# A change to a kernel

A Trainium2 kernel in raw Bass for eight cores. Each change is traced through the code before it is run; then its result is given, and at the end why.

## The inputs

From the reference program:

~~~python
D_MODEL = 1024
BATCH = 1
SEQ = 1024
DEPTH = 1
HG_HEADS = 4
HG_DK = 128
HG_DV = 128
HG_W = HG_HEADS * HG_DK
HG_VW = HG_HEADS * HG_DV
HG_CHUNK = 64
SB_HEADS = 8
SB_DH = 64
SB_W = SB_HEADS * SB_DH
DA_HEADS = 4
DA_DH = 64
DA_DV = 2 * DA_DH
DA_QK = DA_HEADS * 2 * DA_DH
DA_W = DA_HEADS * DA_DV
REL_BUCKETS = 32
REL_MAX_DIST = 128
D_FF = 2816
CONV_W = 3
Q_BLOCK = 128
N_BRANCH = 3
RMS_EPS = 1e-6
IN_SPLITS = (HG_W, HG_W, HG_VW, HG_VW,
             SB_W, SB_W, SB_W,
             DA_QK, DA_QK, DA_W,
             N_BRANCH * D_MODEL)
IN_WIDTH = sum(IN_SPLITS)
kernel_name = 'hybrid_hgrn2_stickbreak_diffattn_block'
_drawn_inputs = setup_inputs
def setup_inputs(seed: int = 0) -> dict:
    key = jax.random.key(seed)
    ks = jax.random.split(key, 18)
    def nrm(k, shape, scale):
        return jax.random.normal(k, shape, jnp.float32) * scale
    ff2 = 2 * D_FF
    return {
        'x': nrm(ks[0], (BATCH, SEQ, D_MODEL), 1.0),
        'attn_norm_w': 1.0 + nrm(ks[1], (DEPTH, D_MODEL), 0.05),
        'w_in': nrm(ks[2], (DEPTH, D_MODEL, IN_WIDTH), D_MODEL ** -0.5),
        'hgrn_lower_bounds': nrm(ks[3], (DEPTH, HG_W), 0.5),
        'hgrn_onorm_w': 1.0 + nrm(ks[4], (DEPTH, HG_DV), 0.05),
        'w_hgrn_out': nrm(ks[5], (DEPTH, HG_VW, D_MODEL), HG_VW ** -0.5),
        'w_sb_out': nrm(ks[6], (DEPTH, SB_W, D_MODEL), SB_W ** -0.5),
        'diff_lambda': nrm(ks[7], (DEPTH, 4, DA_DH), 0.1),
        'diff_onorm_w': 1.0 + nrm(ks[8], (DEPTH, DA_DV), 0.05),
        'w_diff_out': nrm(ks[9], (DEPTH, DA_W, D_MODEL), DA_W ** -0.5),
        'rel_bias': nrm(ks[10], (REL_BUCKETS, DA_HEADS), 0.5),
        'w_out': nrm(ks[11], (DEPTH, D_MODEL, D_MODEL), D_MODEL ** -0.5),
        'ffn_norm_w': 1.0 + nrm(ks[12], (DEPTH, D_MODEL), 0.05),
        'w_up': nrm(ks[13], (DEPTH, D_MODEL, ff2), D_MODEL ** -0.5),
        'conv_w': nrm(ks[14], (DEPTH, CONV_W, ff2), CONV_W ** -0.5),
        'conv_b': nrm(ks[15], (DEPTH, ff2), 0.01),
        'w_down': nrm(ks[16], (DEPTH, D_FF, D_MODEL), D_FF ** -0.5),
        'final_norm_w': 1.0 + nrm(ks[17], (D_MODEL,), 0.05),
    }
def setup_inputs(seed=0):
    import zlib
    import numpy as np
    out = dict(_drawn_inputs(seed))
    spreads = {}
    factors = {'hgrn_onorm_w': 3.697, 'conv_b': 8.0, 'diff_onorm_w': 3.813, 'ffn_norm_w': 3.15}
    for name, (base, spread) in spreads.items():
        noise = np.random.default_rng([zlib.crc32(name.encode()), seed]).standard_normal(out[name].shape)
        drawn = base * np.exp(spread * noise) if base else spread * noise
        out[name] = __import__('jax').numpy.asarray(drawn.astype(out[name].dtype))
    for name, factor in factors.items():
        out[name] = (out[name] * factor).astype(out[name].dtype)
    return out
~~~

## The kernel

This version passes the check below. Parts that the changes do not touch are left out, as marked.

~~~python
from contextlib import ExitStack
import math
import numpy as np
import concourse.bass as bass
from concourse import mybir
F32 = mybir.dt.float32
F32R = mybir.dt.float32r
I32 = mybir.dt.int32
ALU = mybir.AluOpType
ACT = mybir.ActivationFunctionType
AX = mybir.AxisListType
CORES = 8
P = 128
S = 1024
D = 1024
KT = D // P
HALF = 512
NT = S // P
HALO = 2
HALO_ROWS = 32
NQ = P + HALO
OWN = slice(HALO, NQ)
HEADS = 4
DH = 64
BT = 512 // P
LEVELS = 7
STEPS = LEVELS + 1
FT = 2816 // P
DOWN_LAG = 3
EPS = 1e-6
NEG = -1e30
CAUSAL = 3 * NEG
EXP_CAP = 40.0
QK_SCALE = DH ** -0.5
HG_SCALE = P ** -0.5
LAM_INIT = 0.8 - 0.6 * math.exp(0.0)
BUCKETS, MAX_DIST = 32, 128
# ... lines 38 to 45 left out
OWN_FIRST, OWN_BETWEEN = 4, 3
X_SLOT = (0, 1, 2, 3, 4, 2, 3, 0)
NORMS = (2, 3, 0, 4, 1, 5, 6, 7)
PAST = S - P
ASC = S + 1
DESC = 2 * P - 1
ROW = ASC + DESC
HG, SB, DA = range(3)
LEFT, RIGHT, BOTH = range(3)
W_IN = {"hq": 0, "hf": 4, "hv": 8, "hg": 12, "sq": 16, "sk": 20, "sv": 24, "dq": 28, "dk": 32, "dv": 36, "gate": 40}
SLOTS, LATE_SLOTS = 4, 3
RAW_SLOTS, W_RAW, K_RAW, V_RAW, A_RAW = 9, 8, 8, 1, 4
BANKS = 4
# ... lines 59 to 76 left out
    for kind, args in mlp_sequence():
# ... lines 78 to 80 left out
AT = {u: n for n, u in enumerate(UNITS)}
def own_after(q):
    units = [(kind, u) for kind in "QG" for u in range(4)]
    at = q - OWN_FIRST
# ... lines 85 to 97 left out
    add = lambda kind, args, unit, parts=KT: groups.append((kind, args, AT[unit], parts))
    values = lambda b, w: [add("V", (b, half, i), ("in", W_IN[w] + 2 * (half == RIGHT))) for half, i in value_order(b)]
    col = lambda w, u: ("in", W_IN[w] + u)
    for q in range(CHUNKS):
        for half in [half for half, i in value_order(HG) if i == q]:
            add("V", (HG, half, q), ("in", W_IN["hv"] + 2 * (half == RIGHT)), KT if q >= RAW_CHUNKS else 2 * KT)
        for kind, u in own_after(q):
# ... lines 105 to 133 left out
GROUPS = make_groups()
GROUP_AT = {(kind, args): g for g, (kind, args, _, _) in enumerate(GROUPS)}
def last_unit(g, part):
    kind, args, unit, parts = GROUPS[g]
    if kind == "V":
        b, half, i = args
# ... lines 140 to 142 left out
    if kind in ("F", "K"):
# ... lines 144 to 147 left out
def used_events():
    at = {AT["down", f]: ("down_ps", f + 1) for f in range(FT)}
# ... lines 150 to 153 left out
USED = used_events()
# ... lines 155 to 161 left out
LATE = SPLIT_OF[AT["down", 0]]
def before(i):
    size, first = (SLOTS, 0) if i < LATE else (LATE_SLOTS, LATE)
# ... lines 165 to 167 left out
def lo_by(i):
    return "dve" if i < SLOTS else "pool"
# ... lines 170 to 177 stand in the diff
    waiting, consumed = [], set()
    def parts_of(*names, together=1):
        out = []
        for first in range(0, len(names), together):
            block = names[first:first + together]
            counts = [1 if name[0] == "down" else GROUPS[GROUP_AT[name]][3] for name in block]
            for part, name in [(part, name) for part in range(counts[0]) for name in block]:
# ... lines 185 to 188 left out
                unit, count = (AT["down", name[1][0]], 1) if down else (GROUPS[g][2], last_unit(g, part))
# ... lines 190 to 192 left out
                at = state["split"]
# ... lines 194 to 205 left out
    def run(parts, between=()):
        between = list(between)
        for n, steps in enumerate(parts):
            while between and between[0][0] <= n:
                order.append(between.pop(0)[1])
            order.extend(steps)
        order.extend(step for _, step in between)
    def wide(steps):
        return [(at if at <= 16 else 16 + (at - 16) // 2 if at <= 112 else at - 48, step) for at, step in steps]
    values = lambda b: parts_of(*[("V", (b, half, i)) for half, i in value_order(b)])
# ... lines 216 to 223 left out
        at = lambda n, *steps: [(n, step) for step in steps]
# ... lines 225 to 265 left out
    run(values(SB), wide(
        [(3, ("hg_state", 2)), (20, ("hg_halo", 2)), (20, ("hg_turn", 3))] + levels[:1]
        + levels[1:2] + [(30, ("hg_state", 3))] + levels[2:4] + [(41, ("hg_halo", 3))] + levels[4:]))
    order.append(("sb_setup",))
# ... lines 270 to 277 stand in the diff
    da = [(4, ("da_bias",)), (5, ("da_halo", 0)), (4, ("da_halo_exp",)), (9, ("da_logits", 0, 0)), (3, ("da_halo_norm",)),
          (6, ("da_logits", 0, 1)), (4, ("da_exp", 0)), (6, ("da_halo", 1)), (10, ("da_comb", 0)), (18, ("da_turn", 0))]
# ... lines 280 to 299 left out
    run(mlp, [(len(mlp) - at, ("up_tail", 2 * FT + n)) for n, at in enumerate((3,))])
    order.append(("norm3",))
    assert not waiting
    return order
# ... lines 304 to 316 stand in the diff
    for at, step in enumerate(ORDER):
        step_at[step] = at
    group_end = {}
    for g, (_, _, unit, parts) in enumerate(GROUPS):
# ... lines 321 to 326 left out
    slot = 0
    free = []
    for count, at in ((RAW_SLOTS, lambda i: 0),
                      (W_RAW, lambda i: group_end[SPLITS[LATE - SLOTS + i // 2]]),
                      (K_RAW, lambda i: step_at["da_logits", HEADS - 1, 1]),
                      (V_RAW, lambda i: step_at["da_pv", HEADS - 1]),
                      (A_RAW, lambda i: step_at["evac", GROUP_AT["y", (DA, KT - 1)]])):
# ... lines 334 to 338 left out
        at, slot = min(free)
# ... lines 340 to 345 left out
PLACES, ISSUED_AT = make_places()
def product(eng, out, a_hi, a_lo, b_hi, b_lo, start, stop):
    eng.matmul(out, a_hi, b_hi, start=start, stop=False, skip_group_check=True)
    eng.matmul(out, a_hi, b_lo, start=False, stop=False, skip_group_check=True)
    return eng.matmul(out, a_lo, b_hi, start=False, stop=stop, skip_group_check=True)
def f32(ap):
    return ap.bitcast(F32)
def at_least(eng, sem, value):
    if value > 0:
        eng.wait_ge(sem, value)
# ... lines 356 to 359 left out
const_in rows_in sb_const_in done evacuated hi_act hi_pool lo_dve lo_pool
sq_ok sq_half sq_sum_ok xw_ok ss_ok ln_ok rstd_ok col_ps col_ln col_ok y_ok hT_hi hT_lo ones_ok own_ok own_in head_in0 head_in1 halo_in levels_in x_own_in final_in
v_hi values_out q_hi zeroed
sg_ok abs_ok exp_ok lnf_ok logf_ok tiny_ok scan_ok arg_ok hg_x krow_ps turned krow_ok
# ... lines 364 to 370 stand in the diff
c0_ok c1_ok silu_ok a_ok a_hi a_lo down_ps sq3_ok mean3_ok ln3_ok r3_ok yw3_ok y3_dve y3_act stored
"""
def program(nc, dram, out):
    with ExitStack() as outer:
# ... lines 375 to 377 left out
        bias_rows = nc.dram_tensor("bias_rows", [HEADS, ROW], F32).ap()
        def sb(ctx, name, shape, dt=F32):
            return ctx.enter_context(nc.sbuf_tensor(name, shape, dt))
# ... lines 381 to 387 left out
        ident = sb(stay, "ident", [P, P])
# ... lines 389 to 402 left out
        def filler(ctx, name, columns):
            sb(ctx, name, [P, columns])
        region_a, region_b = ExitStack(), ExitStack()
# ... lines 406 to 409 left out
        with ExitStack() as start:
# ... lines 411 to 414 left out
            hot = sb(start, "hot", [BUCKETS, ROW + HEADS])
            lam4 = sb(start, "lam4", [P, 4, DH])
        with ExitStack() as hg:
# ... lines 418 to 423 left out
            sg, later = oT[HG], oT[SB][:].rearrange("p h q -> p (h q)")
# ... lines 425 to 428 left out
            krow = sb(hg, "hg_krow", [1, P])
            levels = sb(hg, "hg_levels", [P, STEPS, P], I32)
# ... lines 431 to 447 stand in the diff
        da_q = sb(region_a, "da_q", [P, HEADS, 2, NQ], F32R)
        hq = sb(region_a, "da_hq", [P, HEADS, HALO_ROWS])
        bias = sb(region_a, "da_bias", [P, 2, S])
        bias_h = sb(region_a, "da_bias_h", [P, S])
# ... lines 452 to 461 left out
        flip = lg[:, 0, HALF:HALF + P]
        filler(region_a, "a_rest", 2 * KT * S - (2 * HEADS * NQ + HEADS * HALO_ROWS + 6 * S + NT * NQ
                                                 + NT * 8 + 3 * KT * NQ + 2 * HEADS * NQ + HEADS * P + 2 * NQ))
        filler(region_b, "v_kept", 2 * NT * 4 * P)
# ... lines 466 to 472 stand in the diff
        x2 = sb(region_b, "x2", [P, KT, NQ])
        sq2 = sb(region_b, "sq2", [P, KT, NQ])
        h2 = sb(region_b, "h2", [P, KT, NQ])
        c = sb(region_b, "c", [P, C_SLOTS, 2, P])
# ... lines 477 to 487 left out
        ps = [outer.enter_context(nc.psum_tensor(f"ps{i}", [P, 2 * HALF], F32)) for i in range(4)]
        bank = lambda b: ps[b // 2][:, (b % 2) * HALF:(b % 2 + 1) * HALF]
        T0, T1 = ps[2], ps[3]
        keys = lambda u: (k01, k23)[u // 2][:, u % 2]
        block = outer.enter_context(nc.Block())
        s = sem
        g_of = lambda kind, *args: GROUP_AT[kind, args]
# ... lines 495 to 498 left out
        xslot = lambda l: (hge[:, 0:HALF], hge[:, HALF:S], logf[:, 0:HALF])[l % 3]
        kq = logf[:, HALF:S]
# ... lines 501 to 506 stand in the diff
                if slot < count:
                    return tiles[:, slot]
                slot -= count
        def x_of(q):
            return xr[X_SLOT[q]][:]
        def x_loaded(eng, q):
            eng.wait_ge(x_in[X_SLOT[q]], 16 if q < X_SLOTS else 32)
        def raw_loaded(eng, n):
            eng.wait_ge(raw_in[n % IN_FLIGHT], 16 * (n // IN_FLIGHT + 1))
# ... lines 516 to 518 left out
        def out_wait(eng, g):
            count = sum(is_plain(n) == is_plain(g) for n in range(g + 1))
            eng.wait_ge(s["values_out" if is_plain(g) else "evacuated"], count)
        def used_wait(eng, n):
            signal, count = USED[n]
# ... lines 524 to 538 left out
        def _(sp):
# ... lines 540 to 585 left out
            for at, step in enumerate(ORDER):
# ... lines 587 to 589 left out
                elif kind == "rows":
                    sp.wait_ge(s["row_ok"], 3)
                    sp.dma_start(bias_rows, rowmask[:]).then_inc(s["rows_out"], 16)
                elif kind == "hg_gate":
                    sp.wait_ge(s["rows_out"], 16)
                    sp.wait_ge(s["hT_lo"], CHUNKS)
                    sp.dma_start(levels[:], dram["hg_levels"]).then_inc(s["levels_in"], 16)
# ... lines 597 to 609 stand in the diff
                        src = bias_rows[0, r % 2:r % 2 + PAST]
                        src = bass.AP(src.tensor, src.offset, [[ROW, HEADS], [1, PAST]])
                        sp.dma_start(bias_h[r:r + (HEADS - 1) * HALO_ROWS + 1:HALO_ROWS, P:S], src).then_inc(s["halo_in"], 16)
# ... lines 613 to 616 left out
                elif kind == "x_own":
                    sp.wait_ge(s["da_pv"], HEADS)
# ... lines 619 to 630 left out
        def _(pool):
            pool.memset(ones[:], 1.0).then_inc(s["ones_ok"], 1)
            def copy(out_ap, in_ap):
                return pool.tensor_scalar(out_ap, in_ap, 1.0, 0.0, ALU.mult, ALU.add)
# ... lines 635 to 647 left out
            for step in ORDER:
# ... lines 649 to 653 left out
                elif kind == "hg_gate":
# ... lines 655 to 659 left out
                    out_wait(pool, g_of("V", HG, RIGHT, 0))
                    copy(v_own[:], v_plain[:, 0, 0]).then_inc(s["zeroed"], 1)
                elif kind == "hg_diag":
                    pool.wait_ge(s["arg_ok"], HEADS)
# ... lines 664 to 686 stand in the diff
                    pool.memset(hq[:], 0.0)
                    pool.memset(bias_h[:, P:S], 0.0).then_inc(s["zeroed"], 1)
                    pool.memset(bias_h[:, 0:P], CAUSAL)
                elif kind == "da_bias":
                    pool.wait_ge(s["halo_in"], 16 * 5)
                    pool.tensor_tensor(bias_h[:, P:S], bias_h[:, P:S], pad[:, P:S], ALU.add).then_inc(s["pad_ok"], 1)
# ... lines 693 to 704 left out
        def _(act):
            act.preload_act_table_set(EXP_LN)
            def split_hi(n):
                if hi_by(n) == "act":
                    make_hi(act, n)
                    act.activation(ring(n, 0), raw_of(SPLITS[n]), ACT.Copy).then_inc(s["hi_act"], 1)
            def evacuate(g):
                kind, args = GROUPS[g][:2]
                ps_g = bank(g % BANKS)
                if kind == "V":
                    b, half, i = args
                    act.wait_ge(s["done"], g + 1)
# ... lines 717 to 723 stand in the diff
                        act.wait_ge(s["zeroed"], 2)
                    if b == HG and i < RAW_CHUNKS:
                        act.wait_ge(s["col_ok"], i + 1)
                        act.activation(v_plain[:, i, 0, cols], ps_g, ACT.Identity, scale=column[:, i:i + 1]).then_inc(s["values_out"], 1)
                    elif b != SB:
                        act.activation(v_plain[:, i, 0, cols], ps_g, ACT.Copy).then_inc(s["values_out"], 1)
                    else:
                        act.activation(v[:, i, 0, cols], ps_g, ACT.Copy).then_inc(s["v_hi"], 1)
# ... lines 732 to 745 stand in the diff
                    cols = slice(HALF * h, HALF * (h + 1))
                    act.wait_ge(s["done"], g + 1)
                    at_least(act, s["turned"], u)
                    act.activation(hge[:, cols], ps_g, ACT.Abs).then_inc(s["abs_ok"], 1)
                    act.wait_ge(s["abs_ok"], n + 1)
                    act.activation(hge[:, cols], hge[:, cols], ACT.Exp, scale=-1.0).then_inc(s["exp_ok"], 1)
                    act.wait_ge(s["exp_ok"], n + 1)
                    act.activation(hge[:, cols], hge[:, cols], ACT.Ln, bias=1.0).then_inc(s["lnf_ok"], 1)
                    if h == 1:
                        out_wait(act, g)
                        act.activation(f128[:, u:u + 1], logf[:, P:P + 1], ACT.Exp).then_inc(s["tiny_ok"], 1)
                        act.activation(k128[:, u:u + 1], hge[:, P:P + 1], ACT.Exp, scale=-1.0).then_inc(s["tiny_ok"], 1)
# ... lines 758 to 773 stand in the diff
                    act.wait_ge(s["zeroed"], 4)
                    act.activation(da_q[:, u, 0], ps_g[:, 0:NQ], ACT.Copy, scale=QK_SCALE)
                    for h in range(2):
                        rows = slice(DH * h, DH * (h + 1))
                        act.activation(hq[rows, u, HALO * h:HALO * (h + 1)], ps_g[rows, 0:HALO], ACT.Copy,
                                       scale=QK_SCALE).then_inc(s["q_hi"], 1)
                elif kind == "out":
                    d = args[0]
                    out_wait(act, g)
# ... lines 783 to 785 left out
            def up(n):
                if n < 2 * FT:
# ... lines 788 to 792 left out
                    act.activation(c[:, f % C_SLOTS, i], bank(g % BANKS)[:, OWN], ACT.Identity, bias=taps[:, 3:4],
                                   scale=taps[:, 2:3]).then_inc(s["c0_ok"], 1)
# ... lines 795 to 802 left out
            def finish(b, part):
# ... lines 804 to 820 left out
                for i in range(2):
                    act.activation(r[:, 2 * i:2 * i + 2], bank(4 + i)[:, 0:2 * NQ].rearrange("p (h q) -> p h q", h=2), ACT.Ln,
                                   bias=eps, scale=1.0 / P).then_inc(s["fin_ln"], 1)
# ... lines 824 to 846 stand in the diff
                        act.activation(oT[SB][rows, u], bank(7)[rows, cols], ACT.Copy).then_inc(s["so_hi"], 1)
            for step in ORDER:
                kind, args = step[0], step[1:]
                if kind == "hi":
# ... lines 851 to 977 left out
        def _(dve):
# ... lines 979 to 983 left out
            def evacuate(g):
                kind, args = GROUPS[g][:2]
                ps_g = bank(g % BANKS)
                if is_plain(g):
                    return
                if kind == "V" or kind == "K":
                    dve.wait_ge(s["v_hi"], HI_GROUPS.index(g) + 1)
                    if kind == "V":
                        b, half, i = args
                        cols = value_cols(half)
                        dst, src, ps_g = v[:, i, 1, cols], v[:, i, 0, cols], ps_g[:, 0:cols.stop - cols.start]
# ... lines 995 to 1002 stand in the diff
                elif kind == "up":
                    up(2 * args[0] + args[1])
                else:
                    dve.wait_ge(s["done"], g + 1)
                    if kind == "Q":
                        queries(g, *args)
                    elif kind == "G":
                        dve.tensor_copy(sg[:, args[1]], ps_g[:, 0:NQ]).then_inc(s["evacuated"], 1)
                    elif kind == "gate":
                        dve.tensor_copy(sig[:, args[0]], ps_g[:, 0:NQ]).then_inc(s["evacuated"], 1)
                    elif kind == "y":
                        merge(g, *args)
                    else:
# ... lines 1016 to 1019 left out
                        dve.tensor_tensor(x2[:, d], ps_g[:, 0:NQ], x_own[:, d], ALU.add).then_inc(s["evacuated"], 1)
            def queries(g, b, u):
                ps_g = bank(g % BANKS)
                if b == HG:
# ... lines 1024 to 1037 stand in the diff
            def log_gates(g, u, h):
                n = 2 * u + h
                ps_g = bank(g % BANKS)
                cols = slice(HALF * h, HALF * (h + 1))
# ... lines 1042 to 1044 left out
                dve.scalar_tensor_tensor(out=logf[:, cols], in0=ps_g, scalar=0.0, in1=hge[:, cols], op0=ALU.min,
                                         op1=ALU.subtract).then_inc(s["logf_ok"], 1)
# ... lines 1047 to 1068 left out
                dve.tensor_tensor(target, banks, sig[:, 2 * p:2 * p + 2], ALU.mult).then_inc(s["evacuated"], 2)
# ... lines 1070 to 1125 left out
            def finish(b, part):
# ... lines 1127 to 1135 left out
                if b == HG:
                    dve.wait_ge(s["sg_ok"], 1)
                    dve.tensor_tensor(r, r, sg[:], ALU.mult).then_inc(s["fin_rg"], 1)
                    dve.wait_ge(s["fin_rg"], 1)
# ... lines 1140 to 1163 stand in the diff
                dve.wait_ge(s["mx_ok"], u + 1)
                dve.tensor_scalar(nm, mx, -1.0, None, ALU.mult).then_inc(s["nm_ok"], 1)
            def difference(u):
# ... lines 1167 to 1170 left out
                dve.tensor_tensor(rl, rs[:, 1:2], neg_lam, ALU.mult).then_inc(s["comb_ok"], 1)
# ... lines 1172 to 1305 left out
        def _(pe):
            def own_product(g, n, kt, moving, first, last):
                return pe.matmul(bank(g % BANKS)[:, 0:NQ], raw_of(n)[:, kt], moving, start=first, stop=last, skip_group_check=True)
            def raw_values(g, part):
# ... lines 1310 to 1314 left out
                return pe.matmul(bank(g % BANKS)[:, cols], x_of(q)[:, k], raw_of(unit)[:, k], start=k == 0, stop=k == KT - 1,
                                 skip_group_check=True)
            def part_of(g, part):
                kind, args, n, parts = GROUPS[g]
                first, last = part == 0, part == parts - 1
                ps_g = bank(g % BANKS)
# ... lines 1321 to 1325 left out
                elif first:
                    if is_split(n):
                        split_wait_all(SPLIT_OF[n] + (0 if kind != "V" else 3 if args[1] == BOTH else 1))
                    else:
                        raw_loaded(pe, n)
                if kind == "V" and args[0] == HG and args[2] < RAW_CHUNKS:
                    pass
                elif kind == "V":
# ... lines 1334 to 1340 stand in the diff
                    mm = product(pe, ps_g[:, 0:tiles * P], hT[:, part, 0, rows], hT[:, part, 1, rows], w_hi, w_lo, first, last)
                elif kind in "FK":
                    cols = slice(HALF * args[-1], HALF * (args[-1] + 1))
                    mm = product(pe, ps_g, ring(SPLIT_OF[n], 0)[:, part], ring(SPLIT_OF[n], 1)[:, part], hT[:, part, 0, cols],
# ... lines 1345 to 1368 left out
            def down(f):
# ... lines 1370 to 1373 left out
                for half in range(2):
                    cols = slice(HALF * half, HALF * (half + 1))
                    w_hi, w_lo = (flat(ring(n, part))[:, cols] for part in range(2))
                    mm = product(pe, T1[:, cols], a_hl[:, f, 0], a_hl[:, f, 1], w_hi, w_lo, False, last)
                    if half == 1 or last:
                        mm.then_inc(s["down_ps"], 1)
            def split_wait_all(n):
# ... lines 1381 to 1432 stand in the diff
                if kind == "mm":
                    part_of(*args)
                elif kind == "down":
                    down(*args)
                elif kind == "column":
# ... lines 1438 to 1440 left out
                    for i in range(PARTIAL):
                        mm = pe.matmul(bank(6 + q)[:, 0:1], sq[:, q, i], ones[:, 0:1], start=i == 0, stop=i == PARTIAL - 1,
                                       skip_group_check=True)
# ... lines 1444 to 1575 left out
                elif kind == "da_pv":
# ... lines 1577 to 1583 left out
                    for j in range(NT):
                        mm = pe.matmul(bank(6)[:, 0:NQ], v_plain[:, j, 0, cols], wT[:, j], start=j == 0, stop=j == NT - 1,
                                       skip_group_check=True)
                    mm.then_inc(s["da_pv"], 1)
                elif kind == "norm2":
# ... lines 1589 to 1593 left out
                    for d in range(KT):
                        pe.matmul(T1[:, P * d:P * (d + 1)], x2[:, d, OWN], ident[:], start=P * d % HALF == 0, stop=False,
                                  skip_group_check=True)
def host_constants():
    i = np.arange(P)
    key, query = i[:, None], i[None, :]
# ... lines 1600 to 1611 stand in the diff
    scaled = np.log(np.maximum(n, 1).astype(np.float32) / exact) / math.log(MAX_DIST / exact)
    large = np.minimum(exact + (scaled * (BUCKETS - exact)).astype(np.int32), BUCKETS - 1)
    bucket = np.where(n < exact, n, large)
    hot = (np.arange(BUCKETS)[:, None] == bucket[None, :]).astype(np.float32)
# ... lines 1616 to 1622 left out
    pick = np.zeros((P, 2 * HEADS), np.float32)
    for u in range(HEADS):
        for h in range(2):
# ... lines 1626 to 1632 stand in the diff
    return w.reshape(r // P, P, c // P, P).transpose(2, 1, 0, 3)
# ... lines 1634 to 1656 left out
    for core in range(CORES):
        first = P * core
        earlier = x[:first][::-1]
        rows = np.concatenate([x[first:first + P], earlier, np.zeros((PAST - first, D), x.dtype)])
        own = np.concatenate([rows[P:P + HALO][::-1], rows[:P]])
# ... lines 1662 to 1667 left out
    dram = {n: nc.dram_tensor("in_" + n, v.shape, mybir.dt.from_np(v.dtype), kind="ExternalInput").ap()
            for n, v in maps[0].items()}
# ... lines 1670 to 1672 left out
    own = [r.results[core]["out0"] for core in range(CORES)]
    return np.ascontiguousarray(np.concatenate(own))[None]
~~~

## The check

Each version is built for the chip and then run in the instruction-level simulator with its race detector on. The run must end, and the outputs must be finite and agree with the reference within bounds. A version can fail by a data race, a semaphore race, a deadlock, NaN or inf, wrong values, a read of memory that it has not written, or a refusal by the build. The simulator fills memory that was never written with NaN and refuses most reads of bytes that still belong to an earlier tile.

## Change 1, to the kernel above

~~~diff
--- before.py
+++ after.py
@@ -170,8 +170,18 @@
 def count_to(by, engine, i):
     return sum(by(m) == engine for m in range(i + 1))
 def is_plain(g):
-    return GROUPS[g][0] == "V" and GROUPS[g][1][0] != SB
+    kind, args = GROUPS[g][:2]
+    return (kind == "V" and args[0] != SB) or (kind == "K" and args[0] == SB)
 HI_GROUPS = [g for g, group in enumerate(GROUPS) if group[0] in "VK" and not is_plain(g)]
+def key_rows(j):
+    if j in (0, NT - 1):
+        return slice(P * j, P * (j + 1))
+    first = P + 2 * P * ((j - 1) // 2) + (j - 1) % 2
+    return slice(first, first + 2 * P - 1, 2)
+def tiles_in(k):
+    return len(SB_BLOCKS[k % NB])
+def paired(k):
+    return sum(tiles_in(n) == 2 for n in range(k + 1))
 def make_order():
     order = []
     state = {"split": 0, "used": 0, "part": 0, "hi": 0}
@@ -270,8 +280,8 @@
     run(parts_of(("Q", (SB, 0)), ("K", (SB, 0, 0)), ("K", (SB, 0, 1))))
     for u in range(1, 4):
         run(parts_of(("K", (SB, u, 0)), ("Q", (SB, u)), ("K", (SB, u, 1))),
-            [(at, ("sb", NT * (u - 1) + j)) for j, at in enumerate((2, 5, 8, 10, 16, 18, 20, 22) if u == 1 else (2, 4, 6, 9, 15, 18, 20, 22))])
-    run(values(DA), [(7 + 4 * j, ("sb", NT * 3 + j)) for j in range(NT + SB_TAIL)])
+            [(at, ("sb", NB * (u - 1) + b)) for b, at in enumerate((2, 6, 11, 17, 21))])
+    run(values(DA), [(at, ("sb", NB * 3 + b)) for b, at in enumerate((5, 14, 23, 31, 39, 46, 52, 58, 64, 70))])
     run(parts_of(*[("K", (DA, u, h)) for u in range(4) for h in range(2)]))
     order.append(("da_load",))
     run(parts_of(*[("Q", (DA, u)) for u in range(4)]))
@@ -304,13 +314,15 @@
 HI_GAP = 3
 DA_FIRST, DA_REST = 24, 24
 LO_LAG = 8
+SB_BLOCKS = ((0,), (1, 2), (3, 4), (5, 6), (7,))
+NB = len(SB_BLOCKS)
+SB_STEPS = HEADS * NB
+MASKED = 2
 TRI, REST, W_EXP, W_LO, PV = 2, 3, 3, 4, 5
-SB_TAIL = PV
 SIG_TILES = ((0, 2 * KT), (2 * KT, 3 * KT))
 NZ, NE, NS, NW = 5, 2, 3, 3
 C_SLOTS = 4
 SILU_LAG, A_LAG, A_HI_LAG, A_LO_LAG = 1, 1, 2, 2
-MASK_COLS = 5 * P + 4 * NQ
 ORDER = make_order()
 def make_places():
     step_at = {}
@@ -364,7 +376,7 @@
 xT_ok state_ps s129_ok s128_ok halo_ps kq_ok step_ps lev_d lev_e lev_x keep_ok
 qe_e qe_ok inter_ps intra_ps o_ok
 fin_sq fin_ss fin_ln fin_r fin_rg fin_o
-mask_ok z_ok zc_ok cap_ok e_ok l_ok sp_ok sp_hi sp_lo tri_ok rest_ok sarg_ok w_ok w_hi w_lo pv_ok so_hi
+mask_ok z_ok zc_dve zc_act cap_ok e_ok l_ok sp_ok both_ok near_ok sp_hi sp_lo tri_ok rest_ok sarg_ok w_ok w_hi w_lo pv_ok so_hi
 row_ps row_ok rows_out lam_step flip_ps bias_own pad_ok lg_ps lg_ok mx_ok nm_ok p_ok comb_ok w_ready
 halo_turned halo_copied halo_put da_turned wT_act wT_dve da_pv da_o
 sig_ok m_sum sq2_ok ss2_ok ln2_ok r2_ok h2_ok
@@ -431,17 +443,19 @@
             by_head = lambda ap: ap.rearrange("p (h t) -> p h t", h=HEADS)
             score = by_head(suffix[:, 0:HALF])
             hg_o = by_head(hge[:, 0:HEADS * NQ])
-        q_bd = sb(region_b, "sb_q", [P, 2, 2, 2 * NQ], F32R)
+        q_sb = sb(region_b, "sb_q", [P, 2, NQ])
         masks = sb(region_b, "sb_masks", [P, 5, P], F32R)
-        negmask = sb(region_b, "sb_negmask", [P, 2, 2 * NQ], F32R)
+        negmask = sb(region_b, "sb_negmask", [P, 3, NQ])
+        with ExitStack() as scratch:
+            k_sb = sb(scratch, "k_sb", [P, 2, S])
+            zc = sb(scratch, "sb_zc", [P, NZ, 2, 2 * NQ])
+            e = sb(scratch, "sb_e", [P, NE, 2, 2 * NQ])
+            sp_hl = sb(scratch, "sb_sp", [P, NS, 2, 2 * NQ], F32R)
+            w_hl = sb(scratch, "sb_w", [P, NW, 2, 2, 2 * NQ], F32R)
+        with ExitStack() as scratch:
+            sb(scratch, "below_masks", [P, 2 * S])
+            mask_raw = sb(scratch, "sb_mask_raw", [P, 5, P])
         k01 = sb(region_b, "k01", [P, 2, 2, S], F32R)
-        with ExitStack() as scratch:
-            zc = sb(scratch, "sb_zc", [P, NZ, 2 * NQ])
-            e = sb(scratch, "sb_e", [P, NE, 2 * NQ])
-            sp_hl = sb(scratch, "sb_sp", [P, NS, 2, 2 * NQ], F32R)
-            w_hl = sb(scratch, "sb_w", [P, NW, 2, 2 * NQ], F32R)
-        with ExitStack() as scratch:
-            mask_raw = sb(scratch, "sb_mask_raw", [P, MASK_COLS])
         k23 = sb(region_b, "k23", [P, 2, 2, S], F32R)
         region_b.close()
         region_a.close()
@@ -466,7 +480,7 @@
         pad = sb(region_b, "da_pad", [P, S])
         m = sb(region_b, "m", [P, KT, NQ])
         region_b.close()
-        filler(region_b, "below_k", 2 * NT * 4 * P + 2 * 2 * 2 * NQ + 5 * P + 2 * 2 * NQ)
+        filler(region_b, "below_k", 2 * NT * 4 * P + 2 * NQ + 5 * P + 3 * NQ)
         raw_k = sb(region_b, "raw_k", [P, K_RAW, KT, P])
         region_b.close()
         x_own = sb(region_b, "x_own", [P, KT, NQ])
@@ -501,6 +515,20 @@
         flat = lambda ap: ap.rearrange("p c t -> p (c t)")
         def ring(i, part):
             return W[:, i % SLOTS, part] if i < LATE else W_late[:, (i - LATE) % LATE_SLOTS, part]
+        def last_use(eng, k):
+            if k % NB < NB - 1:
+                eng.wait_ge(s["rest_ok"], sum(n % NB < NB - 1 for n in range(k + 1)))
+            else:
+                eng.wait_ge(s["tri_ok"], k + 1)
+        def of_tiles(ap, k):
+            return ap[:, 0:tiles_in(k)]
+        def logits(k):
+            n = tiles_in(k)
+            return T0.rearrange("p (h n) -> p h n", h=2)[:, :, 0:n * NQ].rearrange("p h (t q) -> p t h q", t=n)
+        def logits_wait(eng, k):
+            masked = k % NB < MASKED
+            count = sum((n % NB < MASKED) == masked for n in range(k + 1))
+            eng.wait_ge(s["zc_dve" if masked else "zc_act"], count)
         def raw_of(n):
             slot = PLACES[n]
             for tiles, count in ((raw, RAW_SLOTS), (raw_w, W_RAW), (raw_k, K_RAW), (raw_v, V_RAW), (raw_a, A_RAW)):
@@ -597,13 +625,14 @@
                 elif kind == "sb_setup":
                     sp.wait_ge(s["fin_o"], 1)
                     sp.dma_start(mask_raw[:], dram["sb_masks"]).then_inc(s["sb_const_in"], 16)
+                    sp.dma_start(negmask[:], dram["sb_neg"]).then_inc(s["sb_const_in"], 16)
                 elif kind == "da_load":
                     sp.wait_ge(s["done"], past_k)
                     src = bias_rows[0, ASC:ASC + P]
                     src = bass.AP(src.tensor, src.offset, [[1, P], [ROW, HEADS], [1, P]])
                     sp.dma_start(hankel, src).then_inc(s["own_in"], 16)
                     sp.dma_start(flip, dram["flip"]).then_inc(s["own_in"], 16)
-                    sp.wait_ge(s["pv_ok"], HEADS * NT)
+                    sp.wait_ge(s["pv_ok"], SB_STEPS)
                     sp.dma_start(pad[:], dram["pad"]).then_inc(s["halo_in"], 16)
                     sp.wait_ge(s["zeroed"], 4)
                     for r in range(4):
@@ -664,23 +693,26 @@
                     pool.memset(suffix[:, 0:HALF], 0.0).then_inc(s["zeroed"], 1)
                 elif kind == "sb_setup":
                     pool.wait_ge(s["fin_o"], 1)
-                    pool.memset(f32(q_bd[:]), 0.0)
-                    pool.wait_ge(s["sb_const_in"], 16)
-                    copy(masks[:], mask_raw[:, 0:5 * P].rearrange("p (n t) -> p n t", n=5))
-                    copy(negmask[:], mask_raw[:, 5 * P:MASK_COLS].rearrange("p (n t) -> p n t", n=2)).then_inc(s["mask_ok"], 1)
+                    pool.wait_ge(s["sb_const_in"], 32)
+                    copy(masks[:], mask_raw[:]).then_inc(s["mask_ok"], 1)
                 elif kind == "sb":
                     k = args[0]
                     i = k - W_EXP
-                    if 0 <= i < HEADS * NT:
+                    if 0 <= i < SB_STEPS:
                         pool.wait_ge(s["w_ok"], i + 1)
                         at_least(pool, s["pv_ok"], i - NW + 1)
-                        copy(w_hl[:, i % NW, 0], zc[:, i % NZ]).then_inc(s["w_hi"], 1)
-                    if k < HEADS * NT:
+                        copy(of_tiles(w_hl[:, i % NW, 0], i), of_tiles(zc[:, i % NZ], i)).then_inc(s["w_hi"], 1)
+                    if k < SB_STEPS:
                         pool.wait_ge(s["sp_ok"], k + 1)
-                        at_least(pool, s["rest_ok"], k - NS + 1)
-                        copy(sp_hl[:, k % NS, 0], e[:, k % NE]).then_inc(s["sp_hi"], 1)
+                        total = e[:, k % NE, tiles_in(k) - 1]
+                        if tiles_in(k) == 2:
+                            pool.tensor_tensor(total, total, e[:, k % NE, 0], ALU.add).then_inc(s["both_ok"], 1)
+                            pool.wait_ge(s["both_ok"], paired(k))
+                        if k >= NS:
+                            last_use(pool, k - NS)
+                        copy(sp_hl[:, k % NS, 0], total).then_inc(s["sp_hi"], 1)
                         pool.wait_ge(s["sp_hi"], k + 1)
-                        pool.tensor_tensor(sp_hl[:, k % NS, 1], e[:, k % NE], f32(sp_hl[:, k % NS, 0]),
+                        pool.tensor_tensor(sp_hl[:, k % NS, 1], total, f32(sp_hl[:, k % NS, 0]),
                                            ALU.subtract).then_inc(s["sp_lo"], 1)
                 elif kind == "da_load":
                     pool.wait_ge(s["done"], past_k)
@@ -717,7 +749,7 @@
                     if b == SB and (half, i) in ((LEFT, 0), (BOTH, 2)):
                         act.wait_ge(s["state_ps"], 2 if half == LEFT else HEADS)
                     if b == DA and i == 0:
-                        act.wait_ge(s["pv_ok"], 2 * NT if half == LEFT else HEADS * NT)
+                        act.wait_ge(s["pv_ok"], 2 * NB if half == LEFT else SB_STEPS)
                     cols = value_cols(half)
                     ps_g = ps_g[:, 0:cols.stop - cols.start]
                     if b == SB and i == 0 and half == LEFT:
@@ -732,14 +764,14 @@
                 elif kind == "K":
                     b, u, h = args
                     act.wait_ge(s["done"], g + 1)
+                    cols = slice(HALF * h, HALF * (h + 1))
                     if b == SB:
                         act.wait_ge(s["fin_o"], 1)
-                        at_least(act, s["z_ok"], NT * (u - 1))
+                        at_least(act, s["z_ok"], NB * (u - 1))
+                        act.activation(k_sb[:, u % 2, cols], ps_g, ACT.Copy).then_inc(s["values_out"], 1)
                     else:
-                        act.wait_ge(s["pv_ok"], HEADS * NT)
-                    cols = slice(HALF * h, HALF * (h + 1))
-                    slot = k01[:, u % 2] if b == SB else keys(u)
-                    act.activation(slot[:, 0, cols], ps_g, ACT.Copy).then_inc(s["v_hi"], 1)
+                        act.wait_ge(s["pv_ok"], SB_STEPS)
+                        act.activation(keys(u)[:, 0, cols], ps_g, ACT.Copy).then_inc(s["v_hi"], 1)
                 elif kind == "F":
                     u, h = args
                     n = 2 * u + h
@@ -758,16 +790,6 @@
                         act.wait_ge(s["arg_ok"], u + 1)
                         act.activation(key4[:, u], hge[:, 0:P], ACT.Exp)
                         act.activation(hge[:, P:S], hge[:, P:S], ACT.Exp).then_inc(s["hg_x"], 1)
-                elif kind == "Q" and args[0] == SB:
-                    u = args[1]
-                    act.wait_ge(s["done"], g + 1)
-                    if u == 0:
-                        act.wait_ge(s["mask_ok"], 1)
-                    at_least(act, s["z_ok"], NT * (u - 1))
-                    for h in range(2):
-                        rows, cols = slice(DH * h, DH * (h + 1)), slice(NQ * h, NQ * (h + 1))
-                        act.activation(q_bd[rows, u % 2, 0, cols], ps_g[rows, 0:NQ], ACT.Copy,
-                                       scale=QK_SCALE).then_inc(s["q_hi"], 1)
                 elif kind == "Q" and args[0] == DA:
                     u = args[1]
                     act.wait_ge(s["done"], g + 1)
@@ -824,23 +846,25 @@
                 act.wait_ge(s["fin_ln"], 2 * n)
                 act.activation(r, r, ACT.Exp, scale=-0.5).then_inc(s["fin_r"], 1)
             def stick(k):
-                K = HEADS * NT
-                if k < K:
+                if k < SB_STEPS and k % NB >= MASKED:
                     act.wait_ge(s["z_ok"], k + 1)
                     at_least(act, s["w_lo"], k - NZ + 1)
-                    act.activation(zc[:, k % NZ], bank(4 + k % 2)[:, 0:2 * NQ], ACT.Copy).then_inc(s["zc_ok"], 1)
+                    out = of_tiles(zc[:, k % NZ], k).rearrange("p t (h q) -> p t h q", h=2)
+                    act.activation(out, logits(k), ACT.Copy).then_inc(s["zc_act"], 1)
                 i = k - W_EXP
-                if 0 <= i < K:
+                if 0 <= i < SB_STEPS:
                     act.wait_ge(s["sarg_ok"], i + 1)
-                    act.activation(zc[:, i % NZ], zc[:, i % NZ], ACT.Exp).then_inc(s["w_ok"], 1)
-                if k < K:
+                    w = of_tiles(zc[:, i % NZ], i)
+                    act.activation(w, w, ACT.Exp).then_inc(s["w_ok"], 1)
+                if k < SB_STEPS:
                     act.wait_ge(s["cap_ok"], k + 1)
-                    act.activation(e[:, k % NE], e[:, k % NE], ACT.Exp).then_inc(s["e_ok"], 1)
+                    e_k = of_tiles(e[:, k % NE], k)
+                    act.activation(e_k, e_k, ACT.Exp).then_inc(s["e_ok"], 1)
                     act.wait_ge(s["e_ok"], k + 1)
-                    act.activation(e[:, k % NE], e[:, k % NE], ACT.Ln, bias=1.0).then_inc(s["l_ok"], 1)
+                    act.activation(e_k, e_k, ACT.Ln, bias=1.0).then_inc(s["l_ok"], 1)
                 i = k - PV
-                if i >= 0 and i % NT == NT - 1:
-                    u = i // NT
+                if i >= 0 and i % NB == NB - 1:
+                    u = i // NB
                     act.wait_ge(s["pv_ok"], i + 1)
                     for h in range(2):
                         rows, cols = slice(DH * h, DH * (h + 1)), slice(NQ * h, NQ * (h + 1))
@@ -995,8 +1019,7 @@
                     else:
                         b, u, h = args
                         cols = slice(HALF * h, HALF * (h + 1))
-                        slot = k01[:, u % 2] if b == SB else keys(u)
-                        dst, src = slot[:, 1, cols], slot[:, 0, cols]
+                        dst, src = keys(u)[:, 1, cols], keys(u)[:, 0, cols]
                     dve.tensor_tensor(dst, ps_g, f32(src), ALU.subtract).then_inc(s["evacuated"], 1)
                 elif kind == "F":
                     log_gates(g, *args)
@@ -1024,14 +1047,11 @@
                     dve.tensor_scalar(q4[:, u], ps_g[:, OWN], HG_SCALE, None, ALU.mult)
                     dve.tensor_scalar(q_halo[:, u], ps_g[:, 0:HALO], HG_SCALE, None, ALU.mult).then_inc(s["evacuated"], 1)
                 elif b == SB:
+                    dve.wait_ge(s["fin_o"], 1)
+                    at_least(dve, s["z_ok"], NB * (u - 1))
+                    dve.tensor_scalar(q_sb[:, u % 2], ps_g[:, 0:NQ], QK_SCALE, None, ALU.mult).then_inc(s["evacuated"], 1)
+                else:
                     dve.wait_ge(s["q_hi"], 2 * u + 2)
-                    for h in range(2):
-                        rows, cols = slice(DH * h, DH * (h + 1)), slice(NQ * h, NQ * (h + 1))
-                        lo = dve.scalar_tensor_tensor(out=q_bd[rows, u % 2, 1, cols], in0=ps_g[rows, 0:NQ], scalar=QK_SCALE,
-                                                      in1=f32(q_bd[rows, u % 2, 0, cols]), op0=ALU.mult, op1=ALU.subtract)
-                    lo.then_inc(s["evacuated"], 1)
-                else:
-                    dve.wait_ge(s["q_hi"], 8 + 2 * u + 2)
                     lo = dve.scalar_tensor_tensor(out=da_q[:, u, 1], in0=ps_g[:, 0:NQ], scalar=QK_SCALE, in1=f32(da_q[:, u, 0]),
                                                   op0=ALU.mult, op1=ALU.subtract)
                     lo.then_inc(s["evacuated"], 1)
@@ -1140,24 +1160,38 @@
                 onorm = hg_onorm if b == HG else da_onorm
                 dve.scalar_tensor_tensor(out=oT[b][:], in0=o, scalar=onorm, in1=r, op0=ALU.mult, op1=ALU.mult).then_inc(s["fin_o"], 1)
             def stick(k):
-                K = HEADS * NT
-                if k < K:
-                    dve.wait_ge(s["zc_ok"], k + 1)
+                if k < SB_STEPS:
+                    z, e_k = of_tiles(zc[:, k % NZ], k), of_tiles(e[:, k % NE], k)
+                    if k % NB < MASKED:
+                        dve.wait_ge(s["z_ok"], k + 1)
+                        dve.wait_ge(s["sb_const_in"], 32)
+                        at_least(dve, s["w_lo"], k - NZ + 1)
+                        n = tiles_in(k)
+                        mask = negmask[:, k % NB:k % NB + n].rearrange("p t (o q) -> p t o q", o=1).to_broadcast([P, n, 2, NQ])
+                        dve.tensor_tensor(z.rearrange("p t (h q) -> p t h q", h=2), logits(k), mask, ALU.add).then_inc(s["zc_dve"], 1)
+                    logits_wait(dve, k)
                     at_least(dve, s["sp_lo"], k - NE + 1)
-                    dve.tensor_scalar(e[:, k % NE], zc[:, k % NZ], EXP_CAP, None, ALU.min).then_inc(s["cap_ok"], 1)
+                    at_least(dve, s["near_ok"], paired(k - NE))
+                    dve.tensor_scalar(e_k, z, EXP_CAP, None, ALU.min).then_inc(s["cap_ok"], 1)
+                i = k - TRI + 1
+                if 0 <= i < SB_STEPS and tiles_in(i) == 2:
+                    dve.wait_ge(s["both_ok"], paired(i))
+                    dve.tensor_tensor(zc[:, i % NZ], zc[:, i % NZ], e[:, i % NE], ALU.subtract).then_inc(s["near_ok"], 1)
                 i = k - TRI
-                if 0 <= i < K:
+                if 0 <= i < SB_STEPS:
                     dve.wait_ge(s["tri_ok"], i + 1)
-                    dve.tensor_tensor(zc[:, i % NZ], zc[:, i % NZ], bank(6)[:, 0:2 * NQ],
-                                      ALU.subtract).then_inc(s["sarg_ok"], 1)
+                    at_least(dve, s["near_ok"], paired(i))
+                    z_i = of_tiles(zc[:, i % NZ], i)
+                    later = bank(6)[:, 0:2 * NQ].rearrange("p (o n) -> p o n", o=1).to_broadcast([P, tiles_in(i), 2 * NQ])
+                    dve.tensor_tensor(z_i, z_i, later, ALU.subtract).then_inc(s["sarg_ok"], 1)
                 i = k - W_LO
-                if 0 <= i < K:
+                if 0 <= i < SB_STEPS:
                     dve.wait_ge(s["w_hi"], i + 1)
-                    dve.tensor_tensor(w_hl[:, i % NW, 1], zc[:, i % NZ], f32(w_hl[:, i % NW, 0]),
-                                      ALU.subtract).then_inc(s["w_lo"], 1)
-                if k < K:
+                    hi, lo = (of_tiles(w_hl[:, i % NW, part], i) for part in range(2))
+                    dve.tensor_tensor(lo, of_tiles(zc[:, i % NZ], i), f32(hi), ALU.subtract).then_inc(s["w_lo"], 1)
+                if k < SB_STEPS:
                     dve.wait_ge(s["l_ok"], k + 1)
-                    dve.tensor_tensor(e[:, k % NE], e[:, k % NE], zc[:, k % NZ], ALU.max).then_inc(s["sp_ok"], 1)
+                    dve.tensor_tensor(e_k, e_k, z, ALU.max).then_inc(s["sp_ok"], 1)
             def negate_max(u):
                 dve.wait_ge(s["lg_ok"], 1 + 4 * u + 4)
                 dve.tensor_tensor(mx, half_mx[:, 0], half_mx[:, 1], ALU.max).then_inc(s["mx_ok"], 1)
@@ -1334,7 +1368,7 @@
                     b, half, i = args
                     if b == HG and first:
                         pe.wait_ge(s["hT_lo"], normed(i))
-                    rows = slice(P * i, P * (i + 1))
+                    rows = key_rows(i) if b == SB else slice(P * i, P * (i + 1))
                     slot = SPLIT_OF[n] % SLOTS
                     tiles = 4 if half == BOTH else 2
                     w_hi, w_lo = (W[:, slot:slot + tiles, w, part] for w in range(2))
@@ -1381,52 +1415,55 @@
                 for k in ({n, n - 1} if n else {n}):
                     split_wait(pe, k)
             def stick(k):
-                K = HEADS * NT
-                if k < K:
-                    u, j = divmod(k, NT)
-                    if j == 0:
+                if k < SB_STEPS:
+                    u, b = divmod(k, NB)
+                    if b == 0:
                         out_wait(pe, g_of("Q", SB, u))
+                        out_wait(pe, g_of("K", SB, u, 0))
+                    if b == NB // 2:
+                        out_wait(pe, g_of("K", SB, u, 1))
+                    if k == 0:
+                        pe.wait_ge(s["fin_ln"], 2)
                         pe.wait_ge(s["mask_ok"], 1)
-                        out_wait(pe, g_of("K", SB, u, 0))
-                    if j == NT // 2:
-                        out_wait(pe, g_of("K", SB, u, 1))
-                    at_least(pe, s["zc_ok"], k - 1)
-                    if k < 2:
-                        pe.wait_ge(s["fin_ln"], 2)
-                    z, k_u, tile = bank(4 + k % 2)[:, 0:2 * NQ], k01[:, u % 2], slice(P * j, P * (j + 1))
-                    mm = product(pe, z, k_u[:, 0, tile], k_u[:, 1, tile], q_bd[:, u % 2, 0], q_bd[:, u % 2, 1], True, j > 1)
-                    if j < 2:
-                        mm = pe.matmul(z, masks[:, 0], negmask[:, j], start=False, stop=True, skip_group_check=True)
+                    else:
+                        logits_wait(pe, k - 1)
+                    for n, j in enumerate(SB_BLOCKS[b]):
+                        for h in range(2):
+                            rows = slice(DH * h, DH * (h + 1))
+                            mm = pe.matmul(bank(4 + h)[:, NQ * n:NQ * (n + 1)], k_sb[rows, u % 2, key_rows(j)], q_sb[rows, u % 2],
+                                           start=True, stop=True, skip_group_check=True)
                     mm.then_inc(s["z_ok"], 1)
-                later, total = bank(6)[:, 0:2 * NQ], None
+                later = bank(6)[:, 0:2 * NQ]
                 i = k - REST
-                if 0 <= i < K:
-                    j = i % NT
+                if 0 <= i < SB_STEPS and i % NB < NB - 1:
                     pe.wait_ge(s["sarg_ok"], i + 1)
                     for part in range(2):
-                        mm = pe.matmul(later, masks[:, 2 if j == 0 else 4], sp_hl[:, i % NS, part], start=False,
-                                       stop=(j == NT - 1), skip_group_check=True)
+                        mm = pe.matmul(later, masks[:, 1 if i % NB == 0 else 3], sp_hl[:, i % NS, part], start=False, stop=False,
+                                       skip_group_check=True)
                     mm.then_inc(s["rest_ok"], 1)
                 i = k - TRI
-                if 0 <= i < K:
-                    j = i % NT
+                if 0 <= i < SB_STEPS:
+                    b = i % NB
                     pe.wait_ge(s["sp_lo"], i + 1)
                     if i == 0:
                         pe.wait_ge(s["o_ok"], 3)
+                    if b == 0:
+                        at_least(pe, s["sarg_ok"], i)
                     for part in range(2):
-                        mm = pe.matmul(later, masks[:, 1 if j == 0 else 3], sp_hl[:, i % NS, part],
-                                       start=(j == 0 and part == 0), stop=False, skip_group_check=True)
+                        mm = pe.matmul(later, masks[:, (0, 2, 2, 2, 4)[b]], sp_hl[:, i % NS, part], start=b == 0 and part == 0,
+                                       stop=b == NB - 1 and part == 1, skip_group_check=True)
                     mm.then_inc(s["tri_ok"], 1)
                 i = k - PV
                 if i >= 0:
-                    u, j = divmod(i, NT)
+                    u, b = divmod(i, NB)
                     pe.wait_ge(s["w_lo"], i + 1)
-                    if j == 0:
+                    if b == 0:
                         at_least(pe, s["so_hi"], 2 * u)
                         out_wait(pe, g_of("V", SB, *((BOTH, NT - 1) if u < 2 else (RIGHT, 1))))
                     cols = slice(P * u, P * (u + 1))
-                    mm = product(pe, bank(7)[:, 0:2 * NQ], v[:, j, 0, cols], v[:, j, 1, cols], w_hl[:, i % NW, 0],
-                                 w_hl[:, i % NW, 1], j == 0, j == NT - 1)
+                    for n, j in enumerate(SB_BLOCKS[b]):
+                        mm = product(pe, bank(7)[:, 0:2 * NQ], v[:, j, 0, cols], v[:, j, 1, cols], w_hl[:, i % NW, 0, n],
+                                     w_hl[:, i % NW, 1, n], j == 0, j == NT - 1)
                     mm.then_inc(s["pv_ok"], 1)
             for step in ORDER:
                 kind, args = step[0], step[1:]
@@ -1600,12 +1637,13 @@
     eye = np.eye(P, dtype=np.float32)
     own = (key >= query).astype(np.float32)
     past = (key <= query).astype(np.float32)
-    neg = np.zeros((P, 2, 2, NQ), np.float32)
-    neg[:, 0, :, 0:HALO] = NEG
-    neg[:, 0, :, HALO:] = np.where(key >= query, NEG, 0)[:, None]
-    neg[0:2, 1, :, 0] = NEG
-    neg[0:1, 1, :, 1] = NEG
-    sb = np.concatenate([eye, own, 1 - own, past, 1 - past, neg.reshape(P, -1)], axis=1).astype(np.float32)
+    strict = (key < query).astype(np.float32)
+    neg = np.zeros((P, 3, NQ), np.float32)
+    neg[:, 0, 0:HALO] = NEG
+    neg[:, 0, HALO:] = np.where(key >= query, NEG, 0)
+    neg[0, 1, 0:HALO] = NEG
+    neg[0, 2, 0] = NEG
+    sb = np.stack([own, 1 - own, strict, 1 - strict, past], axis=1).astype(np.float32)
     dist = np.concatenate([np.arange(-1, S), np.arange(P - 1, -P, -1)])
     n = np.maximum(dist, 0)
     exact = BUCKETS // 2
@@ -1626,7 +1664,7 @@
             for i in range(HALO):
                 sel[HALO_ROWS * u + HALO * h + i, h] = 1
                 pick[HALO_ROWS * u + HALO * h + i, HEADS * i + u] = 1
-    return {"ident": eye, "flip": np.ascontiguousarray(eye[::-1]), "sb_masks": np.ascontiguousarray(sb), "hot": hot,
+    return {"ident": eye, "flip": np.ascontiguousarray(eye[::-1]), "sb_masks": sb, "sb_neg": neg, "hot": hot,
             "row_mask": row_mask, "hg_levels": level, "sel": np.concatenate([sel, pick], axis=1)}
 def col_tiles(w):
     r, c = w.shape
~~~

### Trace

1. Hunks in order.
- `is_plain`, `key_rows`, `tiles_in`, `paired`: SB keys become plain groups (`values_out`); key tiles 1 to 6 are interleaved in pairs.
- `make_order`: five SB steps per head, with new positions.
- Constants: `SB_BLOCKS`, `NB`=5, `SB_STEPS`=20, `MASKED`=2.
- Semaphores: `zc_ok` becomes `zc_dve`/`zc_act`; `both_ok` and `near_ok` are new.
- Allocation: `q_sb`, `k_sb`, wider `zc`, `e`, `w_hl`; `mask_raw` moves; `below_k` changes.
- Helpers `last_use`, `logits`, `logits_wait`.
- SP: `negmask` is loaded directly. Pool: pair totals. ACT: K copies, unmasked logits. DVE: SB queries, masking, near term. PE: fp32 logits in banks 4 and 5, prefix sums in bank 6, values into bank 7. Host: masks.

2. Does `key_rows` cover every key once? j=0 gives 0..127. j=1 gives `slice(128, 383, 2)`, 128 rows: 128, 130, ..., 382. j=2 starts at 129 and ends at 383. j=6 gives first = 128+512+1 = 641, ending at 895. j=7 gives 896..1023. V uses `key_rows(i) if b == SB`, so weights and values share the permutation. DA keeps contiguous rows.

3. Is the stick-breaking sum still right? In a pair, row p holds keys 2p (near) and 2p+1. Pool makes `e[...,1]` = near + far. DVE's `zc - e` then subtracts sp_near from the near tile and the total from the far one. TRI with mask 2 (`key < query`) adds totals of rows p' < p; REST with mask 3 adds the remainder, so bank 6 then holds the whole block. Block 0 uses 0/1 (own, 1-own), block 4 uses 4 (inclusive `past`) and needs no REST. `(0, 2, 2, 2, 4)[b]` matches the stack order own, 1-own, strict, 1-strict, past.

4. Masks for halo queries. The old rows were 0:2 for query 0 and 0:1 for query 1, positions 128 and 129. Now tile 1 row 0 (128) is masked for both queries and tile 2 row 0 (129) for query 0. These are equal. With z = -1e30, exp gives 0, ln(1)=0 and max gives 0; the final exp gives 0. No NaN arises.

5. PSUM logits. Bank `4 + h` receives tile n at columns 130n, at most 260 of 512. Are two row tiles in one bank? h=0 (rows 0 to 63) writes only bank 4 and h=1 only bank 5. The Trainium skill's PSUM page forbids different row tiles in one bank at once; these differ in bank. `z_ok` is on the last matmul, and the skill's tensor page says matmuls complete in program order, packed row tiles included. The second `start=True` in a bank clears bits, not the first tile's data, and nothing accumulates there. Before step k, PE has `logits_wait(pe, k - 1)`; at k=0 it has `fin_ln` 2, covering both banks.

6. `logits_wait` counts. k=0 is masked: `zc_dve` 1. k=4 is unmasked: members 2, 3, 4, so `zc_act` 3. k=6 is masked: 0, 1, 5, 6, so 4. Each semaphore has one incrementing engine in step order.

7. Bank 6. TRI(i) follows REST(i-1), which waits `sarg_ok` i. After a block 4 no REST exists, and `if b == 0: at_least(pe, s["sarg_ok"], i)` replaces it. At i=5, sarg of step 4 has read the bank before `start=True`. REST(i) waits `sarg_ok` i+1, after DVE's read.

8. Slots at k=7 (block 2).
- `zc` slot 2: ACT waits `w_lo` 3, step 2's last reader; Pool's copy came before it.
- `e` slot 1: DVE waits `sp_lo` 6 and `near_ok` paired(5)=3, so steps 1, 2, 3; step 5 is single. Both readers of step 5 are done.
- `sp_hl` slot 1: Pool calls `last_use(4)`: block 4, so `tri_ok` 5. For a non-last block, `rest_ok` counts four per head; `last_use(5)` wants 5, and the fifth REST is step 5's.
- `w_hl` slot for i=4: `pv_ok` 2 frees step 1.
At k=0, `paired(-2)` sums an empty range, 0.

9. DVE and Pool on `e`. Pool writes `total` after `sp_ok`; `both_ok` gates its own reread and DVE's near subtraction. DVE and Pool then both only read. `sarg` waits `near_ok`, so the read after write on DVE has its semaphore; masking is followed by `logits_wait(dve, k)` before the cap.

10. Cycle within a step? DVE step k: near needs Pool step k-1; sarg(k-2) needs TRI at PE step k, which needs `sp_lo` from Pool step k-2. ACT's exp for k-3 needs sarg from DVE step k-1. Pool's `last_use(k-3)` needs REST at PE step k, needing sarg from DVE step k-1. All edges point backwards or to independent work.

11. Order across groups. K(2,0) evacuation needs `z_ok` 5, from step 4 at position 21 of the u=1 run; earlier. Block 2 (rows 384..639) crosses 512, and PE waits for K half 1 at `b == NB // 2`; block 1 ends at 383. That half's evacuation comes from the preceding run; its lag stands in lines left out. DA values: LEFT needs `pv_ok` 10, from step 14 before that run. RIGHT 0 needs 20, from step 24 at position 70. Were the order LEFT 0..7 then RIGHT, RIGHT 0 would end with part 71, after 70. `value_order` is left out, but raw positions without `wide` and the i == 0 waits agree with it.

12. `mask_raw` lies 2048 floats above the base, over `zc` slots 0 and 1 (2048..3088). The first `zc` write follows `z_ok`, which follows PE's `mask_ok`, after Pool's read. `q_sb` and `k_sb` writes wait `fin_o`. `negmask` is read after `sb_const_in` 32, the full sum of both DMAs. `raw_k` and `keys` come after `pv_ok` 20 or later steps.

13. Space. From the masks onward: before, 2200+8192 = 10392 floats; now 1290+2048+2600+1040+1560+3120 = 11658, that is 5064 bytes more at this point of the stack. Other phases of `region_b` are left out, so the total cannot be formed. `below_k` repeats 260+640+390 correctly.

14. Counters and legality. SB queries no longer raise `q_hi`, and DA now waits `2u + 2`; consistent. Each SB query raises `evacuated` once; K raises `values_out` on ACT, and DVE returns early on `is_plain`. DVE instructions have one PSUM input each (logits with the SBUF mask; bank 6 with `zc`). Pool touches only SBUF. Patterns have at most three free dimensions. `T0.rearrange` is called on the tensor itself, where nearby code slices first; the described `tensor.rearrange` form covers it, with slight doubt.

15. No fault followed to an end. The riskiest new access is the in-place pair total in `e` with its near subtraction, closed by `both_ok` and by `at_least(dve, s["near_ok"], paired(k - NE))`. Residual doubt is space and the build. The forecast is a pass.

Verdict before the run: it passes the check (chance of passing: 75 in 100).

### Result

The version failed with a data race.

~~~text
RaceCondition: Single-core race (core 0)
WRITE(m) without proper synchronization with prior op WRITE(raw_k) that updates raw_in6 to 112, but this WRITE only waited on raw_in6 >= 96. The prior op is SDMA packets on HWDGE queue of SP (qSPDynamicHW) engines 0,1,2,3,4,5,6,7,8,9,10,11,12,13,14,15 (#106 on engine 0).
Prior Instruction I-312 :  SP DMACopy wait:S[raw_in6]>=96 out=[dt.float32@raw_k_set:[[8192, 128], [1, 1024]]] in=[dt.float32@in_weights_set+10223616:[[1024, 128], [1, 1024]]] queue=qSPDynamicHW mode=Copy oob_is_err=True cce_op=AluOpType.bypass single_packet=False ant_dge_precooked=True  update:S[raw_in6]+=16
Current Instruction I-2613 : DVE TensorTensor out=[dt.float32@m_set+260:[[1040, 128], [1, 260]]] in=[dt.float32@ps1_set:[[1024, 128], [512, 2], [1, 130]], dt.float32@sig_set+260:[[3120, 128], [1, 260]]] op=AluOpType.mult  update:S[evacuated]+=2
~~~

## Trying a fix

DVE writes `m` from float 260 of its row while the `raw_k` load by SP may be in flight: the load raises `raw_in6` to 112, the write is ordered only after 96. After `v_kept` (8192 floats) `pad` takes 1024, so `m` fills 9216 to 10256. The old `below_k` put `raw_k` at 8192 + 2200 = 10392. The changed line gives 8192 + 260 + 640 + 390 = 9482, inside `m`; its pair at 9476 to 9736 is the first to cross. Step 13 compared only the sum. `k01` slipped to about 9482 likewise, so later writes of `m` also meet the keys' place. A repair has to supply 910 floats, 7 * NQ, under both. Placed after the SB scratch stacks close, they leave the scratch peak alone; a wait would still let `m` overwrite loaded weights.

~~~diff
--- before.py
+++ after.py
@@ -456,4 +456,5 @@
             sb(scratch, "below_masks", [P, 2 * S])
             mask_raw = sb(scratch, "sb_mask_raw", [P, 5, P])
+        filler(region_b, "above_m", 7 * NQ)
         k01 = sb(region_b, "k01", [P, 2, 2, S], F32R)
         k23 = sb(region_b, "k23", [P, 2, 2, S], F32R)
@@ -481,5 +482,5 @@
         m = sb(region_b, "m", [P, KT, NQ])
         region_b.close()
-        filler(region_b, "below_k", 2 * NT * 4 * P + 2 * NQ + 5 * P + 3 * NQ)
+        filler(region_b, "below_k", 2 * NT * 4 * P + 2 * NQ + 5 * P + 3 * NQ + 7 * NQ)
         raw_k = sb(region_b, "raw_k", [P, K_RAW, KT, P])
         region_b.close()
~~~

`raw_k` starts at 10392 again, 136 floats above the end of `m`, and ends at 18584, as before the change; `k01` starts within a few floats of the same place, above `m` too. That is below the scratch peak of 9482 + 10368, about 19850, which already built, so space should hold. The scratch stays put, and the DA keys laid over it still wait for `pv_ok` 20. The remaining risk is a later fault that this race hid, in the tail after the merge. Chance of passing: 88 in 100.

The patched version passed the check.

The run confirms that moving the buffers ends the race; no chip ran the patched version. It cures the fault and gives up no overlap, only 910 floats of row. "A repair has to supply 910 floats, 7 * NQ, under both" asks too much: `raw_k` needs 10256 - 9482 = 774 to clear `m`, and the message names only `raw_k`. The need of the hunk above `k01` is not proven. "a wait would still let `m` overwrite loaded weights" holds for a wait on the load's count.

## Why change 1 failed

Buffers of `region_b` laid out in separate stacks share bytes whenever their ranges cross, so either the ranges or a wait must keep live ones apart. Before the change a gap of 136 floats between `m` and `raw_k` did so. Nothing else orders the load against the write of `m`. A chip would be harmed: weights or merged sums can be overwritten. The Trainium skill's DMA page says that a DMA's data has landed only at its full semaphore count.

The trace in hindsight. Step 13 went wrong. It closed with "`below_k` repeats 260+640+390 correctly", as if the filler had only to clear `q_sb`, `masks` and `negmask`. The lines just above it allocate `pad` and `m`; comparing their end with the new start would have shown the overlap. The old start cleared `m` only because the old query and mask buffers were larger. Step 12 asked when `raw_k` is loaded relative to `pv_ok`, but not against `m`.

Step 13's growth figure is also false. Before the change `k01` (4096 floats) lay under the scratch of 1300 + 520 + 1560 + 1560 = 4940, so from the query buffer on the peak was 2200 + 4096 + 4940, about 11236, not 10392. Against 11658 the growth is about 422 floats, or about 1,700 bytes, not 5064. The patched version keeps that peak, because its filler comes after the scratch stacks close.

To carry over. When a change moves a buffer in a reused region, add up the start and end of every buffer in the other layouts of that region that can be live at the same time, and compare them with the new range. Where the ranges cross, move one of them, or, if the use of one buffer can end before the other is written, let a wait keep the two apart.
